# Phase 1 weight loading and splitting at finer grain: half-piece loads, per-row hi/lo split counts, and per-row waits in the projections

A Trainium2 kernel in raw Bass, reviewed for correctness before it was run.

## The reference

~~~python
import jax, jax.numpy as jnp
from jax import lax
import numpy as np
D_MODEL = 1024
BATCH = 1
SEQ = 2048
DEPTH = 1
GRID_W = 64
Q_BLOCK = 128
ROPE_THETA = 10000.0
EPS = 1e-6
D_MIX = D_MODEL
A_HEAD_DIM = 64
A_WIDTH = D_MIX // 2
A_HEADS = A_WIDTH // A_HEAD_DIM
A_KV_HEADS = 2
B_WIDTH = D_MIX - A_WIDTH
B_V_HEAD_DIM = 128
B_HEADS = B_WIDTH // B_V_HEAD_DIM
B_NOPE_DIM = 64
B_ROPE_DIM = 32
B_QK_DIM = B_NOPE_DIM + B_ROPE_DIM
B_Q_RANK = 384
B_KV_RANK = 256
_SIZES = (
    A_WIDTH,
    A_KV_HEADS * A_HEAD_DIM,
    A_KV_HEADS * A_HEAD_DIM,
    A_WIDTH,
    B_Q_RANK,
    B_KV_RANK,
    B_ROPE_DIM,
    B_WIDTH,
)
N_IN = int(sum(_SIZES))
_SPLITS = tuple(int(v) for v in np.cumsum(_SIZES)[:-1])
kernel_name = "hybrid_gqa_mla_parallel_groups"
def rms_norm(x, g):
    xf = x.astype(jnp.float32)
    y = xf * lax.rsqrt(jnp.mean(xf * xf, axis=-1, keepdims=True) + EPS)
    return (y * g.astype(jnp.float32)).astype(x.dtype)
def axial_rope_tables(seq_len, dim):
    rows = seq_len // GRID_W
    row = jnp.repeat(jnp.arange(rows, dtype=jnp.float32), GRID_W)
    col = jnp.tile(jnp.arange(GRID_W, dtype=jnp.float32), rows)
    half = dim // 2
    inv = 1.0 / (ROPE_THETA ** (jnp.arange(0, half, 2, dtype=jnp.float32) / half))
    ang_r = row[:, None] * inv[None, :]
    ang_c = col[:, None] * inv[None, :]
    return jnp.cos(ang_r), jnp.sin(ang_r), jnp.cos(ang_c), jnp.sin(ang_c)
def _rotate(xh, cos, sin):
    x1, x2 = jnp.split(xh, 2, axis=-1)
    return jnp.concatenate([x1 * cos - x2 * sin, x1 * sin + x2 * cos], axis=-1)
def apply_axial_rope(x, tables):
    cr, sr, cc, sc = tables
    xf = x.astype(jnp.float32)
    xr, xc = jnp.split(xf, 2, axis=-1)
    out = jnp.concatenate([_rotate(xr, cr, sr), _rotate(xc, cc, sc)], axis=-1)
    return out.astype(x.dtype)
def blocked_attention(q, k, v):
    bsz, n_heads, s_len, dk = q.shape
    n_kv = k.shape[1]
    grp = n_heads // n_kv
    dv = v.shape[-1]
    nb = s_len // Q_BLOCK
    scale = 1.0 / float(np.sqrt(dk))
    qb = q.reshape(bsz, n_kv, grp, nb, Q_BLOCK, dk).transpose(3, 0, 1, 2, 4, 5)
    def one_block(qblk):
        s = jnp.einsum('bkgqd,bksd->bkgqs', qblk, k).astype(jnp.float32) * scale
        p = jax.nn.softmax(s, axis=-1).astype(v.dtype)
        return jnp.einsum('bkgqs,bksd->bkgqd', p, v)
    out = lax.map(one_block, qb)
    out = out.transpose(1, 0, 4, 2, 3, 5)
    return out.reshape(bsz, s_len, n_heads * dv)
def setup_inputs(seed: int = 0) -> dict:
    key = jax.random.key(seed)
    ks = jax.random.split(key, 16)
    f32 = jnp.float32
    def w(k, shape, fan_in):
        return jax.random.normal(k, shape, f32) * (fan_in ** -0.5)
    def gain(k, shape):
        return 1.0 + 0.02 * jax.random.normal(k, shape, f32)
    return {
        "x": jax.random.normal(ks[0], (BATCH, SEQ, D_MODEL), f32),
        "norm_in": gain(ks[1], (DEPTH, D_MODEL)),
        "w_in": w(ks[2], (DEPTH, D_MODEL, N_IN), D_MODEL),
        "a_q_norm": gain(ks[3], (DEPTH, A_HEAD_DIM)),
        "a_k_norm": gain(ks[4], (DEPTH, A_HEAD_DIM)),
        "b_cq_norm": gain(ks[5], (DEPTH, B_Q_RANK)),
        "b_ckv_norm": gain(ks[6], (DEPTH, B_KV_RANK)),
        "w_uq": w(ks[7], (DEPTH, B_Q_RANK, B_HEADS * B_QK_DIM), B_Q_RANK),
        "w_ukv": w(ks[8], (DEPTH, B_KV_RANK, B_HEADS * (B_NOPE_DIM + B_V_HEAD_DIM)), B_KV_RANK),
        "b_q_norm": gain(ks[9], (DEPTH, B_QK_DIM)),
        "b_k_norm": gain(ks[10], (DEPTH, B_QK_DIM)),
        "w_out": w(ks[11], (DEPTH, D_MIX, D_MODEL), D_MIX),
    }
def reference(x, norm_in, w_in, a_q_norm, a_k_norm, b_cq_norm, b_ckv_norm,
              w_uq, w_ukv, b_q_norm, b_k_norm, w_out):
    bsz, s_len, _ = x.shape
    rope_a = axial_rope_tables(s_len, A_HEAD_DIM)
    rope_b = axial_rope_tables(s_len, B_ROPE_DIM)
    h = x
    for l in range(DEPTH):
        xn = rms_norm(h, norm_in[l])
        proj = jnp.einsum('bsd,dn->bsn', xn, w_in[l])
        a_q, a_k, a_v, a_g, b_cq, b_ckv, b_kr, b_g = jnp.split(proj, _SPLITS, axis=-1)
        q = a_q.reshape(bsz, s_len, A_HEADS, A_HEAD_DIM).transpose(0, 2, 1, 3)
        k = a_k.reshape(bsz, s_len, A_KV_HEADS, A_HEAD_DIM).transpose(0, 2, 1, 3)
        v = a_v.reshape(bsz, s_len, A_KV_HEADS, A_HEAD_DIM).transpose(0, 2, 1, 3)
        q = apply_axial_rope(rms_norm(q, a_q_norm[l]), rope_a)
        k = apply_axial_rope(rms_norm(k, a_k_norm[l]), rope_a)
        y_a = blocked_attention(q, k, v)
        c_q = rms_norm(b_cq, b_cq_norm[l])
        c_kv = rms_norm(b_ckv, b_ckv_norm[l])
        qb = jnp.einsum('bsr,rn->bsn', c_q, w_uq[l]).reshape(bsz, s_len, B_HEADS, B_QK_DIM)
        kvb = jnp.einsum('bsr,rn->bsn', c_kv, w_ukv[l]).reshape(
            bsz, s_len, B_HEADS, B_NOPE_DIM + B_V_HEAD_DIM)
        k_nope, vb = jnp.split(kvb, [B_NOPE_DIM], axis=-1)
        k_rope = jnp.broadcast_to(b_kr[:, :, None, :], (bsz, s_len, B_HEADS, B_ROPE_DIM))
        kb = jnp.concatenate([k_nope, k_rope], axis=-1)
        qb = rms_norm(qb, b_q_norm[l]).transpose(0, 2, 1, 3)
        kb = rms_norm(kb, b_k_norm[l]).transpose(0, 2, 1, 3)
        qb = jnp.concatenate([qb[..., :B_NOPE_DIM],
                              apply_axial_rope(qb[..., B_NOPE_DIM:], rope_b)], axis=-1)
        kb = jnp.concatenate([kb[..., :B_NOPE_DIM],
                              apply_axial_rope(kb[..., B_NOPE_DIM:], rope_b)], axis=-1)
        vb = vb.transpose(0, 2, 1, 3)
        y_b = blocked_attention(qb, kb, vb)
        y = jnp.concatenate([y_a * jax.nn.silu(a_g), y_b * jax.nn.silu(b_g)], axis=-1)
        h = h + jnp.einsum('bsm,md->bsd', y, w_out[l])
    return h
_drawn_inputs = setup_inputs
def setup_inputs(seed=0):
    import zlib
    import numpy as np
    out = dict(_drawn_inputs(seed))
    spreads = {}
    factors = {'norm_in': 8.0,
     'a_q_norm': 8.0,
     'a_k_norm': 8.0,
     'b_cq_norm': 8.0,
     'b_ckv_norm': 8.0,
     'b_q_norm': 8.0,
     'b_k_norm': 8.0}
    for name, (base, spread) in spreads.items():
        noise = np.random.default_rng([zlib.crc32(name.encode()), seed]).standard_normal(out[name].shape)
        drawn = base * np.exp(spread * noise) if base else spread * noise
        out[name] = __import__('jax').numpy.asarray(drawn.astype(out[name].dtype))
    for name, factor in factors.items():
        out[name] = (out[name] * factor).astype(out[name].dtype)
    return out
~~~

## The kernel before

This version passed the check below.

Parts that the change does not touch are left out, as marked.

~~~python
from contextlib import ExitStack
import numpy as np
import concourse.bass as bass
from concourse import mybir
F32 = mybir.dt.float32
F16 = mybir.dt.float16
ALU = mybir.AluOpType
ACT = mybir.ActivationFunctionType
AX = mybir.AxisListType.X
P = 128
SEQ, D = 2048, 1024
EPS = 1e-6
GRID_W, THETA = 64, 10000.0
HA, GA, DA = 8, 2, 64
HB, NOPE, ROPE, DVB = 4, 64, 32, 128
DB = NOPE + ROPE
RQ, RKV = 384, 256
NIN = 2464
KT = D // P
TILES = SEQ // P
PAIRS = TILES // 2
QB = 512
NQ = SEQ // QB
QT = QB // P
CAK, CBQ, CBK, NZ = 512, 640, 1024, 1408
CHUNKS = [128 * c for c in range(5)] + [CBQ + DB * c for c in range(8)]
NZP = CHUNKS[-1] + P
NCH = len(CHUNKS)
PROJ = {"cq": (1280, 384), "ckv": (1664, 288), "aq": (0, 512), "akv": (512, 256), "ag": (768, 512), "bg": (1952, 512)}
PORDER = ["cq", "ckv", "aq", "akv", "ag", "bg"]
def rope_tables():
    rows = SEQ // GRID_W
    row = np.repeat(np.arange(rows, dtype=np.float32), GRID_W)
    col = np.tile(np.arange(GRID_W, dtype=np.float32), rows)
# ... lines 35 to 42 left out
def phase1(nc, x, w_in, w_uq, w_ukv, g_in, g_cq, g_ckv, g_heads, trig, eye, QA, KA, QBd, KBd, VA, VB, G):
    with ExitStack() as ctx:
        sb = lambda n, s, d=F32: ctx.enter_context(nc.sbuf_tensor("p1_" + n, s, d))
        ps = lambda n, s, d=F32: ctx.enter_context(nc.psum_tensor("p1_" + n, s, d))
        sem = lambda n: ctx.enter_context(nc.semaphore("p1_" + n))
# ... lines 48 to 74 left out
        R = sb("R", [P, 2, NZ])
# ... lines 76 to 122 left out
        s_vst = sem("v_stored")
        s_gst = sem("gate_stored")
        RC = 9
        ZST = 12 * 16
        ZG = [(0, 7), (7, 13), (13, 20), (20, 26)]
        xt = x.rearrange("b (t p) d -> (b t) p d", p=P)
        trt = trig.rearrange("(t p) c -> t p c", p=P)
        w3 = w_in.rearrange("l (k p) n -> (l p) k n", p=P)
        pieces = []
        for name in PORDER[0:5] + ["uq", "ukv"] + PORDER[5:]:
            raw = w_raw[:, len(pieces) % 2, :]
            if name in PROJ:
                c0, w = PROJ[name]
                pieces.append((raw[:, 0:KT * w].rearrange("p (k n) -> p k n", k=KT), w3[:, :, c0:c0 + w], gin,
                               w_hi[:, :, c0:c0 + w], w_lo[:, :, c0:c0 + w]))
            elif name == "uq":
                pieces.append((raw[:, 0:3 * 384].rearrange("p (k n) -> p k n", k=3),
                               w_uq.rearrange("l (k p) n -> (l p) k n", p=P), gcq, uq_hi, uq_lo))
            else:
                pieces.append((raw[:, 0:2 * 768].rearrange("p (k n) -> p k n", k=2),
                               w_ukv.rearrange("l (k p) n -> (l p) k n", p=P), gckv, ukv_hi, ukv_lo))
        PIECE = {"cq": 1, "ckv": 2, "aq": 3, "akv": 4, "ag": 5, "uq": 6, "ukv": 7, "bg": 8}
        def loop(eng, body):
            body(0, True, False)
            with eng.Fori(1, PAIRS - 1) as i:
                body(i, False, False)
            body(PAIRS - 1, False, True)
        block = ctx.enter_context(nc.Block())
        @block.sync
        def _(sp):
            sp.dma_start(xin[:, 0, :], xt[0]).then_inc(s_x[0], 16)
            sp.dma_start(gin[:, :], g_in.rearrange("l (k p) -> (l p) k", p=P), allow_slow_non_contiguous=True).then_inc(s_const, 16)
            sp.dma_start(eye32[:, :], eye).then_inc(s_const, 16)
            sp.dma_start(gcq[:, :], g_cq.rearrange("l (k p) -> (l p) k", p=P), allow_slow_non_contiguous=True).then_inc(s_const, 16)
            sp.dma_start(gckv[:, :], g_ckv.rearrange("l (k p) -> (l p) k", p=P), allow_slow_non_contiguous=True).then_inc(s_const, 16)
            for n, (raw, src, gain, hi, lo) in enumerate(pieces):
                if n >= 2:
                    sp.wait_ge(s_whi, n - 1)
                    sp.wait_ge(s_wlo, n - 1)
                sp.dma_start(raw, src).then_inc(s_w[n % 2], 16)
                if n == 1:
                    sp.dma_start(xin[:, 1, :], xt[1]).then_inc(s_x[1], 16)
                    sp.dma_start(trg[:, 0, :], trt[0]).then_inc(s_trig[0], 16)
                    sp.dma_start(gains[:, :], g_heads.partition_broadcast(P)).then_inc(s_gains, 16)
            def tile(i, h, first, last):
                t = i * 2 + h
                if not (last and h == 1):
                    if not (first and h == 0):
                        sp.wait_ge(s_rc, t * RC)
                    sp.dma_start(trg[:, 1 - h, :], trt[t + 1]).then_inc(s_trig[1 - h], 16)
                if not last:
                    sp.wait_ge(s_dx, t * 2 + 2)
                    sp.dma_start(xin[:, h, :], xt[t + 2]).then_inc(s_x[h], 16)
                if h == 0 and not first:
                    sp.wait_ge(s_zt, t * 4)
                    store_z(i - 1)
                sp.wait_ge(s_vhi, t + 1)
                sp.wait_ge(s_vlo, t + 1)
                sp.dma_start(VA[t], va[:, :, :]).then_inc(s_vst, 16)
                sp.dma_start(VB[t], vb[:, :, :]).then_inc(s_vst, 16)
                sp.wait_ge(s_ring, t * 9 + 9)
                sp.dma_start(G[t], g32[:, :]).then_inc(s_gst, 16)
            def store_z(pr):
                for s in range(2):
                    for h2 in range(2):
                        rows = slice(64 * h2, 64 * h2 + 64)
                        sp.dma_start(QA[s].rearrange("(c h) pr r t -> h pr r c t", h=2)[h2, pr],
                                     zT[rows, NCH * s:NCH * s + 4, :]).then_inc(s_zst, 16)
# ... lines 191 to 193 left out
                    sp.dma_start(KBd[s].rearrange("h pr r t -> pr r h t")[pr],
                                 zT[0:DB, NCH * s + 9:NCH * s + 13, :]).then_inc(s_zst, 16)
            loop(sp, lambda i, first, last: [tile(i, h, first, last) for h in range(2)])
            sp.wait_ge(s_zt, TILES * 4)
            store_z(PAIRS - 1)
# ... lines 199 to 208 left out
        def _(act):
            def x_hi(t, h):
# ... lines 211 to 213 left out
                act.wait_ge(s_ax, t * 3 + 1)
                act.activation(st[:, 1:2], st[:, 0:1], ACT.Sqrt, bias=eps[:, :], scale=1.0 / D).then_inc(s_ax, 1)
                act.wait_ge(s_dx, t * 2 + 1)
                if not zero(t):
                    act.wait_ge(s_xtp, t * 2)
                act.activation(xh[:, :], xin[:, h, :], ACT.Copy, scale=st[:, 2:3]).then_inc(s_ax, 1)
            def evac(t, n, *pairs):
                act.wait_ge(s_proj, t * 9 + n + 1)
                for dst, src in pairs:
                    last = act.activation(dst, src, ACT.Copy)
                last.then_inc(s_ring, 1)
            def z_hi(t, h):
                act.wait_ge(s_rc, t * RC + RC)
                if not zero(t):
                    act.wait_ge(s_zp, t * 4)
                act.activation(zh[:, 0:NZ], R[:, h, :], ACT.Copy).then_inc(s_zh, 1)
            def z_evac(t, h, pair):
                for n, (a, b) in enumerate(ZG):
                    act.wait_ge(s_zp, t * 4 + n + 1)
                    if n == 0 and h == 0 and pair is not None:
                        act.wait_ge(s_zst, pair * ZST)
                    act.activation(zT[:, a:b, P * h:P * h + P], trp[n % 3][:, 0:b - a, :], ACT.Copy).then_inc(s_zt, 1)
            def split_hi(n):
                raw, src, gain, hi, lo = pieces[n]
                act.wait_ge(s_w[n % 2], n // 2 * 16 + 16)
                for k in range(raw.shape[1]):
                    op = act.activation(hi[:, k, :], raw[:, k, :], ACT.Copy, scale=gain[:, k:k + 1])
                op.then_inc(s_whi, 1)
            def tile(i, h, first, last):
                t = i * 2 + h
                Rh = R[:, h, :]
                new = first and h == 0
                if not (last and h == 1):
                    x_hi(t + 1, 1 - h)
                if not (first and h == 0):
                    z_hi(t - 1, 1 - h)
                ls = lstat[:, h, :]
                if not (first and h == 0):
                    act.wait_ge(s_dlat, t * 2)
                evac(t, 0, (cq32[:, :], ring[0][:, 0:RQ]))
                evac(t, 1, (ckv32[:, :], ring[1][:, 0:RKV + ROPE]))
                act.wait_ge(s_ring, t * 9 + 2)
                act.activation(junk[:, 0:RQ], cq32[:, :], ACT.Square, accum_out=ls[:, 0:1]).then_inc(s_lat, 1)
                act.activation(junk[:, RQ:RQ + RKV], ckv32[:, 0:RKV], ACT.Square, accum_out=ls[:, 1:2]).then_inc(s_lat, 1)
                act.wait_ge(s_lat, t * 5 + 2)
                act.activation(ls[:, 2:3], ls[:, 0:1], ACT.Sqrt, bias=eps[:, :], scale=1.0 / RQ).then_inc(s_lat, 1)
                act.activation(ls[:, 3:4], ls[:, 1:2], ACT.Sqrt, bias=eps[:, :], scale=1.0 / RKV).then_inc(s_lat, 1)
                if new:
                    split_hi(3)
                act.wait_ge(s_dlat, t * 2 + 1)
                if not (first and h == 0):
                    act.wait_ge(s_ltp, t * 2)
                act.activation(lat_hi[:, 0:RQ], cq32[:, :], ACT.Copy, scale=ls[:, 4:5])
                act.activation(lat_hi[:, RQ:], ckv32[:, 0:RKV], ACT.Copy, scale=ls[:, 5:6]).then_inc(s_lat, 1)
                evac(t, 2, (Rh[:, 0:512], ring[2][:, :]))
                if new:
                    split_hi(4)
                if not (first and h == 0):
                    act.wait_ge(s_vlo, t)
                evac(t, 3, (Rh[:, CAK:CBQ], ring[0][:, 0:128]), (va32[:, :], ring[0][:, 128:256]))
                if new:
                    split_hi(5)
                    split_hi(6)
                if not (first and h == 0):
                    act.wait_ge(s_gst, t * 16)
                evac(t, 4, (g32[:, 0:512], ring[1][:, :]))
                kb = Rh[:, CBK:NZ].rearrange("p (h d) -> p h d", d=DB)
                act.activation(kb[:, :, NOPE:DB], ckv32[:, RKV:RKV + ROPE].unsqueeze(1).to_broadcast([P, HB, ROPE]), ACT.Copy)
# ... lines 282 to 297 left out
                act.activation(va[:, :, DA:2 * DA], va32[:, :].rearrange("p (g d) -> p g d", d=DA), ACT.Copy)
                act.activation(vb[:, :, DVB:2 * DVB], vb32[:, :, :], ACT.Copy).then_inc(s_vhi, 1)
                act.wait_ge(s_hsum, t * 2 + 2)
                act.activation(rstat[:, 1, 0:10], rstat[:, 0, 0:10], ACT.Sqrt, bias=eps[:, :], scale=1.0 / DA)
                act.activation(rstat[:, 1, 10:18], rstat[:, 0, 10:18], ACT.Sqrt, bias=eps[:, :], scale=1.0 / DB).then_inc(s_hdev, 1)
                act.wait_ge(s_proj, t * 9 + 9)
                act.activation(g32[:, 512:], ring[2][:, :], ACT.Copy).then_inc(s_ring, 1)
            act.wait_ge(s_const, 64)
            act.activation(ident[:, :], eye32[:, :], ACT.Copy).then_inc(s_ident, 1)
            act.wait_ge(s_eps, 1)
            x_hi(0, 0)
            for n in range(3):
                split_hi(n)
            loop(act, lambda i, first, last: [tile(i, h, first, last) for h in range(2)])
            z_hi(TILES - 1, 1)
            z_evac(TILES - 1, 1, None)
        @block.vector
        def _(dve):
            def x_rstd(t, h):
                dve.wait_ge(s_ax, t * 3 + 2)
                dve.reciprocal(stat[:, h, 2:3], stat[:, h, 1:2]).then_inc(s_dx, 1)
            def x_lo(t, h):
                dve.wait_ge(s_dx, t * 2 + 1)
                dve.wait_ge(s_ax, t * 3 + 3)
                if not zero(t):
                    dve.wait_ge(s_xtp, t * 2)
                dve.scalar_tensor_tensor(out=xl[:, :], in0=xin[:, h, :], scalar=stat[:, h, 2:3], in1=xh[:, :],
                                         op0=ALU.mult, op1=ALU.subtract).then_inc(s_dx, 1)
            def xt_evac(t, h):
                for s in range(2):
                    dve.wait_ge(s_xtp, t * 2 + s + 1)
                    dve.tensor_copy(xT[:, h, s], xtp[s][:, :, :]).then_inc(s_xt, 1)
            def z_lo(t, h):
                dve.wait_ge(s_zh, t + 1)
                if not zero(t):
                    dve.wait_ge(s_zp, t * 4)
                dve.tensor_tensor(zl[:, 0:NZ], R[:, h, :], zh[:, 0:NZ], ALU.subtract).then_inc(s_zl, 1)
            def split_lo(n):
                raw, src, gain, hi, lo = pieces[n]
                dve.wait_ge(s_whi, n + 1)
                for k in range(raw.shape[1]):
                    op = dve.scalar_tensor_tensor(out=lo[:, k, :], in0=raw[:, k, :], scalar=gain[:, k:k + 1],
                                                  in1=hi[:, k, :], op0=ALU.mult, op1=ALU.subtract)
                op.then_inc(s_wlo, 1)
            def tile(i, h, first, last):
                t = i * 2 + h
                Rh = R[:, h, :]
                if not (last and h == 1):
                    x_rstd(t + 1, 1 - h)
                if not (first and h == 0):
                    z_lo(t - 1, 1 - h)
                if not (last and h == 1):
                    x_lo(t + 1, 1 - h)
                ls = lstat[:, h, :]
                dve.wait_ge(s_lat, t * 5 + 4)
                dve.reciprocal(ls[:, 4:6], ls[:, 2:4]).then_inc(s_dlat, 1)
                if first and h == 0:
                    split_lo(3)
                dve.wait_ge(s_dlat, t * 2 + 1)
                dve.wait_ge(s_lat, t * 5 + 5)
                dve.scalar_tensor_tensor(out=lat_lo[:, 0:RQ], in0=cq32[:, :], scalar=ls[:, 4:5], in1=lat_hi[:, 0:RQ],
                                         op0=ALU.mult, op1=ALU.subtract)
                dve.scalar_tensor_tensor(out=lat_lo[:, RQ:], in0=ckv32[:, 0:RKV], scalar=ls[:, 5:6], in1=lat_hi[:, RQ:],
                                         op0=ALU.mult, op1=ALU.subtract).then_inc(s_dlat, 1)
                dve.wait_ge(s_ltp, t * 2 + 1)
                dve.tensor_copy(latT[:, 0:6, :], trp[0][:, 0:6, :])
                dve.wait_ge(s_ltp, t * 2 + 2)
                dve.tensor_copy(latT[:, 6:10, :], trp[1][:, 0:4, :]).then_inc(s_lt, 1)
                if first and h == 0:
                    for n in range(4, 8):
# ... lines 368 to 375 left out
                dve.wait_ge(s_vhi, t + 1)
                dve.tensor_tensor(va[:, :, 0:DA], va32[:, :].rearrange("p (g d) -> p g d", d=DA), va[:, :, DA:2 * DA], ALU.subtract)
                dve.tensor_tensor(vb[:, :, 0:DVB], vb32[:, :, :], vb[:, :, DVB:2 * DVB], ALU.subtract).then_inc(s_vlo, 1)
                dve.wait_ge(s_hdev, t + 1)
                for a, b, n in ((0, 10, DA), (10, 18, DB)):
                    dve.tensor_scalar(rstat[:, 3, a:b], rstat[:, 0, a:b], 1.0 / n, EPS, ALU.mult, ALU.add)
                dve.reciprocal(rstat[:, 2, :], rstat[:, 1, :]).then_inc(s_rc, 1)
                dve.wait_ge(s_rc, t * RC + 1)
                dve.tensor_tensor(rstat[:, 4, :], rstat[:, 2, :], rstat[:, 3, :], ALU.mult).then_inc(s_rc, 1)
                dve.wait_ge(s_rc, t * RC + 2)
                dve.scalar_tensor_tensor(out=rstat[:, 5, :], in0=rstat[:, 4, :], scalar=-0.5, in1=rstat[:, 2, :],
                                         op0=ALU.mult, op1=ALU.mult).then_inc(s_rc, 1)
                dve.wait_ge(s_rc, t * RC + 3)
                dve.scalar_tensor_tensor(out=rstat[:, 2, :], in0=rstat[:, 5, :], scalar=1.5, in1=rstat[:, 2, :],
                                         op0=ALU.add, op1=ALU.mult).then_inc(s_rc, 1)
                dve.wait_ge(s_rc, t * RC + 4)
                ra = Rh[:, 0:CBQ].rearrange("p (h d) -> p h d", d=DA)
                rb = Rh[:, CBQ:].rearrange("p (h d) -> p h d", d=DB)
                dve.tensor_tensor(ra, ra, rstat[:, 2, 0:10].unsqueeze(2).to_broadcast([P, 10, DA]), ALU.mult)
                dve.tensor_tensor(rb, rb, rstat[:, 2, 10:18].unsqueeze(2).to_broadcast([P, 8, DB]), ALU.mult).then_inc(s_rc, 1)
                dve.wait_ge(s_rc, t * RC + 5)
                if first and h == 0:
                    dve.wait_ge(s_gains, 16)
                dve.tensor_tensor(Rh, Rh, gains[:, :], ALU.mult).then_inc(s_rc, 1)
                dve.wait_ge(s_rc, t * RC + 6)
                dve.wait_ge(s_trig[h], i * 16 + 16)
# ... lines 402 to 404 left out
                for r, t2, nh, c0, w in parts:
# ... lines 406 to 409 left out
                    for f in range(2):
                        last_op = dve.tensor_tensor(tv[:, :, :, f, :], rv[:, :, :, 1 - f, :],
                                                    sv[:, :, f, :].unsqueeze(1).to_broadcast([P, nh, 2, c]), ALU.mult)
                last_op.then_inc(s_rc, 1)
                dve.wait_ge(s_rc, t * RC + 7)
                for r, t2, nh, c0, w in parts:
                    last_op = dve.tensor_tensor(r, r, tr[:, c0:c0 + w].unsqueeze(1).to_broadcast([P, nh, w]), ALU.mult)
                last_op.then_inc(s_rc, 1)
                dve.wait_ge(s_rc, t * RC + 8)
                for r, t2, nh, c0, w in parts:
                    last_op = dve.tensor_tensor(r, r, t2, ALU.add)
                last_op.then_inc(s_rc, 1)
            dve.memset(eps[:, :], EPS).then_inc(s_eps, 1)
            x_rstd(0, 0)
            x_lo(0, 0)
            xt_evac(0, 0)
            dve.wait_ge(s_const, 64)
            for n in range(3):
                split_lo(n)
            loop(dve, lambda i, first, last: [tile(i, h, first, last) for h in range(2)])
            z_lo(TILES - 1, 1)
        @block.tensor
        def _(pe):
            def project(t, n, w, terms, new):
                if not (new and n < 3):
                    pe.wait_ge(s_ring, t * 9 + n - 2)
                for m, (a, b) in enumerate(terms):
                    last = pe.matmul(ring[n % 3][:, 0:w], a, b, start=(m == 0), stop=(m == len(terms) - 1))
                last.then_inc(s_proj, 1)
            def proj_in(t, h, name, n, new):
                c0, w = PROJ[name]
                if new:
                    pe.wait_ge(s_whi, PIECE[name])
                    pe.wait_ge(s_wlo, PIECE[name])
                cols = slice(c0, c0 + w)
                terms = []
                for k in range(KT):
                    terms += [(xT[:, h, 0, k, :], w_hi[:, k, cols]), (xT[:, h, 0, k, :], w_lo[:, k, cols]),
                              (xT[:, h, 1, k, :], w_hi[:, k, cols])]
                project(t, n, w, terms, new)
            def transpose_x(t, h):
                for s, src in enumerate((xh, xl)):
                    if s == 0:
                        pe.wait_ge(s_ax, t * 3 + 3)
                    else:
                        pe.wait_ge(s_dx, t * 2 + 2)
                    if not zero(t):
                        pe.wait_ge(s_xt, t * 2 - 1 + s)
                    for k in range(KT):
                        last = pe.transpose(xtp[s][:, k, :], src[:, k * P:(k + 1) * P], ident[:, :])
                    last.then_inc(s_xtp, 1)
            def transpose_latents(t, new):
                pe.wait_ge(s_lat, t * 5 + 5)
                pe.wait_ge(s_dlat, t * 2 + 2)
                if not new:
                    pe.wait_ge(s_lt, t)
                for b, (c0, nk) in enumerate(((0, 3), (RQ, 2))):
                    for s, src in enumerate((lat_hi, lat_lo)):
                        for k in range(nk):
                            last = pe.transpose(trp[b][:, s * nk + k, :], src[:, c0 + k * P:c0 + (k + 1) * P], ident[:, :])
                    last.then_inc(s_ltp, 1)
            def transpose_z(t, after, groups):
# ... lines 472 to 475 left out
                for n in groups:
# ... lines 477 to 479 left out
                    if n == 3:
                        pe.wait_ge(s_zt, t * 4 + 1)
                    for j in range(a, b):
                        c0 = CHUNKS[j % NCH]
                        src = zh if j < NCH else zl
                        last = pe.transpose(trp[n % 3][:, j - a, :], src[:, c0:c0 + P], ident[:, :])
                    last.then_inc(s_zp, 1)
            def tile(i, h, first, last):
                t = i * 2 + h
                new = first and h == 0
                pe.wait_ge(s_xt, t * 2 + 2)
                proj_in(t, h, "cq", 0, new)
                proj_in(t, h, "ckv", 1, new)
                proj_in(t, h, "aq", 2, new)
                if not new:
                    if not (first and h == 1):
                        pe.wait_ge(s_zt, t * 4 - 4)
                proj_in(t, h, "akv", 3, new)
                transpose_latents(t, new)
                proj_in(t, h, "ag", 4, new)
                pe.wait_ge(s_lt, t + 1)
                if new:
                    pe.wait_ge(s_whi, PIECE["ukv"])
                    pe.wait_ge(s_wlo, PIECE["ukv"])
                terms = []
                for k in range(3):
                    terms += [(latT[:, k, :], uq_hi[:, k, :]), (latT[:, k, :], uq_lo[:, k, :]), (latT[:, 3 + k, :], uq_hi[:, k, :])]
                project(t, 5, 384, terms, new)
                for n in range(2):
                    cols = slice(384 * n, 384 * n + 384)
                    terms = []
                    for k in range(2):
                        terms += [(latT[:, 6 + k, :], ukv_hi[:, k, cols]), (latT[:, 6 + k, :], ukv_lo[:, k, cols]),
                                  (latT[:, 8 + k, :], ukv_hi[:, k, cols])]
                    project(t, 6 + n, 384, terms, new)
                if not new:
                    transpose_z(t - 1, t + 1, (0, 1, 2))
                if not (last and h == 1):
                    transpose_x(t + 1, 1 - h)
                if not new:
                    transpose_z(t - 1, t + 1, (3,))
                proj_in(t, h, "bg", 8, new)
            pe.wait_ge(s_ident, 1)
            pe.wait_ge(s_ones, 4)
            transpose_x(0, 0)
            loop(pe, lambda i, first, last: [tile(i, h, first, last) for h in range(2)])
            transpose_z(TILES - 1, None, (0, 1, 2, 3))
def zero(t):
    return isinstance(t, int) and t == 0
def x_count(t, h):
    return (t - h) * 8 + 16
def phase2(nc, QA, KA, QBd, KBd, VA, VB, YA, YB, w_out, w_raw):
    STEPS = 8
    HALF = 3 * STEPS
    N = SEQ // QB * HB
    N32, NP = 4, 12
    MPAIRS = 8
    LEAD = 10
    PV_HALVES = [1, 2, 1, 2, 2, 1, 3, 2] + [3, 2, 3, 3, 2, 2, 3, 3] + [2, 2, 2, 2, 1, 1, 2, 1]
    PV_CARRY = 9
    COPY_AT = {5: -1, 11: 0, 18: 1}
    TURN_AT = {6: 1, 14: 2, 22: 3}
    KW = 2 * QB
    ONE = 64.0
    with ExitStack() as ctx:
        sb = lambda n, s, d=F32: ctx.enter_context(nc.sbuf_tensor("p2_" + n, s, d))
        ps = lambda n, s, d=F32: ctx.enter_context(nc.psum_tensor("p2_" + n, s, d))
        sem = lambda n: ctx.enter_context(nc.semaphore("p2_" + n))
# ... lines 548 to 601 left out
        UNITS = [(0, "a"), (1, "a"), (0, "b")]
# ... lines 603 to 622 left out
        def _(sp):
            def load_q(i, pos):
                g, kind = UNITS[pos]
                if kind == "a":
                    for s, dsts in ((0, (qa_hh[g][0:64, :], qa_hh[g][64:128, :])), (1, (qa_lm[g][0:64, :],))):
                        src = QA[s].rearrange("(g h) (q two) r t -> g (h q) r two t", g=GA, two=2)[g, i]
                        for dst in dsts:
                            sp.dma_start(dst.rearrange("r (two t) -> r two t", two=2), src).then_inc(s_q[pos], 16)
                else:
                    for dst, s, r0, r1 in ((qb_1[0:96, :], 0, 0, 96), (qb_1[96:128, :], 0, 0, 32),
                                           (qb_2[0:64, :], 0, 32, 96), (qb_2[64:128, :], 1, 0, 64),
                                           (qb_3[0:32, :], 1, 64, 96), (qb_3[64:96, :], 1, 64, 96)):
                        src = QBd[s].rearrange("h (q two) r t -> (h q) r two t", two=2)[i]
                        sp.dma_start(dst.rearrange("r (two t) -> r two t", two=2), src[r0:r1]).then_inc(s_q[pos], 16)
            def load_kb(h):
                for dst, s, r0, r1 in ((kb_1[0:96, :], 0, 0, 96), (kb_1[96:128, :], 1, 0, 32),
                                       (kb_2[0:64, :], 1, 32, 96), (kb_2[64:128, :], 0, 0, 64),
                                       (kb_3[0:32, :], 0, 64, 96), (kb_3[64:96, :], 0, 64, 96)):
                    src = KBd[s, h].rearrange("pr r t -> r pr t")[r0:r1]
                    sp.dma_start(dst.rearrange("r (pr t) -> r pr t", pr=PAIRS), src).then_inc(s_kb, 16)
            def load_bm(i, h):
                sp.dma_start(kb_m[:, :].rearrange("r (pr t) -> r pr t", pr=PAIRS),
# ... lines 645 to 649 left out
            def store_y(i, pos):
                sp.wait_ge(s_y, y_before(i, pos) + (2 if pos < 2 else 1))
                g, kind = UNITS[pos]
                if kind == "a":
# ... lines 654 to 689 left out
        def _(pool):
# ... lines 691 to 694 left out
            def unit(i, pos, first):
# ... lines 696 to 708 left out
                pool.tensor_tensor(yout[:, pos % 2, :, 0:w], src, rden[:, :].unsqueeze(2).to_broadcast([P, QT, w]),
                                   ALU.mult).then_inc(s_y, 1)
            def lo(i, s, first):
                n = i * HALF + s
                pool.wait_ge(s_hi, n + 1)
                if not (first and s < NP):
                    pool.wait_ge(s_pv, n + 1 - NP)
                pool.tensor_tensor(pl[:, s % NP, :, :].rearrange("p a b -> p (a b)"), p32[:, s % N32, :],
                                   ph[:, s % NP, :, :].rearrange("p a b -> p (a b)"), ALU.subtract).then_inc(s_lop, 1)
            def body(i, first, last):
                for s in range(1, HALF, 2):
# ... lines 720 to 726 left out
        def _(act):
            def copy_acc(i, pos, first):
                act.wait_ge(s_pv, i * HALF + pos * STEPS + STEPS)
                if not first:
                    act.wait_ge(s_y, y_before(i, pos))
                act.activation(acc_sb[:, :, :].rearrange("p (b j) c -> p b j c", b=2), accv, ACT.Copy).then_inc(s_acc, 1)
            def step(i, s, first):
                n = i * HALF + s
# ... lines 735 to 738 left out
                act.activation(p32[:, s % N32, :], st[:, s % 2, :, :].rearrange("p a b -> p (a b)"), ACT.Exp,
                               scale=scale).then_inc(s_exp, 1)
                act.wait_ge(s_exp, n + 1)
                if not (first and s < NP):
                    act.wait_ge(s_pv, n + 1 - NP)
                act.activation(ph[:, s % NP, :, :].rearrange("p a b -> p (a b)"), p32[:, s % N32, :], ACT.Copy).then_inc(s_hi, 1)
            def body(i, first, last):
                for s in range(HALF):
# ... lines 747 to 752 left out
        def _(dve):
# ... lines 754 to 759 left out
            def max_done(u, upar):
                dve.wait_ge(s_red, (u + 1) * MPAIRS)
                dve.tensor_reduce(rowmax[:, upar, :], part[:, upar, :].rearrange("p (j k) -> p j k", k=4), AX, ALU.max).then_inc(s_md, 1)
                dve.wait_ge(s_md, u * 3 + 1)
                dve.tensor_scalar(mpair[:, upar, :, 0], rowmax[:, upar, :], -1.0 / ONE, None, ALU.mult).then_inc(s_md, 1)
                dve.wait_ge(s_md, u * 3 + 2)
                dve.scalar_tensor_tensor(out=mpair[:, upar, :, 1], in0=rowmax[:, upar, :], scalar=-1.0 / ONE,
                                         in1=mpair[:, upar, :, 0], op0=ALU.mult, op1=ALU.subtract).then_inc(s_md, 1)
            def rows(u, pos):
                g, kind = UNITS[pos]
# ... lines 770 to 772 left out
                else:
                    dve.tensor_copy(qb_3[32:34, :], mx[32:34, 0, :])
                    dve.tensor_copy(qb_3[96:98, :], mx[96:98, 0, :]).then_inc(s_mr, 1)
            def lo(i, s, first):
                n = i * HALF + s
                dve.wait_ge(s_hi, n + 1)
                if not (first and s < NP):
                    dve.wait_ge(s_pv, n + 1 - NP)
                dve.tensor_tensor(pl[:, s % NP, :, :].rearrange("p a b -> p (a b)"), p32[:, s % N32, :],
                                  ph[:, s % NP, :, :].rearrange("p a b -> p (a b)"), ALU.subtract).then_inc(s_lo, 1)
            def denominator(i, pos, first):
                dve.wait_ge(s_acc, i * 3 + pos + 1)
# ... lines 785 to 926 left out
def phase3(nc, x, w_raw, YA, YB, G, out):
    WS = 64.0
    with ExitStack() as ctx:
        sb = lambda n, s, d=F32: ctx.enter_context(nc.sbuf_tensor("p3_" + n, s, d))
        ps = lambda n, s, d=F32: ctx.enter_context(nc.psum_tensor("p3_" + n, s, d))
        sem = lambda n: ctx.enter_context(nc.semaphore("p3_" + n))
# ... lines 933 to 1002 left out
        def _(act):
# ... lines 1004 to 1008 left out
            def split_hi(c):
                for k in range(KT // 2):
                    ks, cols = slice(2 * k, 2 * k + 2), slice(c * 512, (c + 1) * 512)
                    act.activation(w_hi[:, ks, cols], w_raw[:, ks, cols], ACT.Copy, scale=WS).then_inc(s_whi, 1)
            split_hi(0)
            silu(0, 0, 0, True)
            def tile(t, h, i, first, last):
                act.wait_ge(s_yg, t * 2 + 2)
                if not (first and h == 0):
                    act.wait_ge(s_tp, t * 2)
                act.activation(yh[:, :], yg[:, h, :], ACT.Copy).then_inc(s_yh, 1)
                if first and h == 0:
                    split_hi(1)
                if not (last and h == 1):
                    silu(t + 1, 1 - h, i if h == 0 else i + 1, first and h == 0)
                for s in range(2):
                    act.wait_ge(s_tp, t * 2 + s + 1)
                    if not first:
                        act.wait_ge(s_po, t * 2 - 2)
                    act.activation(yT[:, h, s], tp[s][:, :, :], ACT.Copy).then_inc(s_yt, 1)
            loop(act, tile)
        @block.vector
        def _(dve):
            def gate(t, h, i, early):
                dve.wait_ge(s_y[h], i * 48 + 48)
                dve.wait_ge(s_sg, t + 1)
                if not early:
                    dve.wait_ge(s_yh, t - 1)
                    dve.wait_ge(s_yl, t - 1)
                dve.tensor_tensor(yg[:, h, 0:512], ya[:, h].rearrange("p h d -> p (h d)"), sg[:, h, 0:512], ALU.mult).then_inc(s_yg, 1)
                dve.tensor_tensor(yg[:, h, 512:], yb[:, h].rearrange("p h d -> p (h d)"), sg[:, h, 512:], ALU.mult).then_inc(s_yg, 1)
            def residual(t, h, i, early):
                for c in range(2):
# ... lines 1042 to 1046 left out
                    dve.scalar_tensor_tensor(out=res[:, h, cols], in0=po[h][c][:, :], scalar=1.0 / WS, in1=xr[:, h, cols],
                                             op0=ALU.mult, op1=ALU.add).then_inc(s_res, 1)
            def split_lo(c):
                for k in range(KT // 2):
                    ks, cols = slice(2 * k, 2 * k + 2), slice(c * 512, (c + 1) * 512)
                    dve.wait_ge(s_whi, c * (KT // 2) + k + 1)
                    dve.scalar_tensor_tensor(out=w_lo[:, ks, cols], in0=w_raw[:, ks, cols], scalar=WS,
                                             in1=w_hi[:, ks, cols], op0=ALU.mult, op1=ALU.subtract).then_inc(s_wlo, 1)
            split_lo(0)
            gate(0, 0, 0, True)
            def tile(t, h, i, first, last):
                dve.wait_ge(s_yh, t + 1)
                if not (first and h == 0):
                    dve.wait_ge(s_tp, t * 2)
                dve.tensor_tensor(yl[:, :], yg[:, h, :], yh[:, :], ALU.subtract).then_inc(s_yl, 1)
                if first and h == 0:
                    split_lo(1)
# ... lines 1064 to 1070 left out
        def _(pe):
            def turn(t, first):
                for s, src in enumerate((yh, yl)):
                    pe.wait_ge(s_yh if s == 0 else s_yl, t + 1)
                    if not first:
                        pe.wait_ge(s_yt, t * 2 - 1 + s)
# ... lines 1077 to 1079 left out
            def tile(t, h, i, first, last):
                pe.wait_ge(s_yt, t * 2 + 2)
                for c in range(2):
# ... lines 1083 to 1085 left out
                    for k in range(KT):
                        if first and h == 0 and k % 2 == 0:
                            pe.wait_ge(s_wlo, c * (KT // 2) + k // 2 + 1)
                        for m, (s, w) in enumerate(((0, w_hi), (0, w_lo), (1, w_hi))):
                            mm = pe.matmul(po[h][c][:, :], yT[:, h, s, k, :], w[:, k, cols],
# ... lines 1091 to 1097 left out
def layer(nc, x, w_in, w_uq, w_ukv, g_in, g_cq, g_ckv, g_heads, trig, eye, w_out, out):
    dram = lambda n, s, d=F16: nc.dram_tensor("scratch_" + n, s, d, kind="Internal").ap()
    QA = dram("qa", [2, HA, PAIRS, DA, 2 * P])
    KA = dram("ka", [2, GA, PAIRS, DA, 2 * P])
    QBd = dram("qb", [2, HB, PAIRS, DB, 2 * P])
    KBd = dram("kb", [2, HB, PAIRS, DB, 2 * P])
    VA = dram("va", [TILES, P, GA, 2 * DA + 1])
    VB = dram("vb", [TILES, P, HB, 2 * DVB + 1])
    G = dram("g", [TILES, P, D], F32)
    YA = dram("ya", [GA, HB, TILES, P, DA], F32)
    YB = dram("yb", [HB, TILES, P, DVB], F32)
    phase1(nc, x, w_in, w_uq, w_ukv, g_in, g_cq, g_ckv, g_heads, trig, eye, QA, KA, QBd, KBd, VA, VB, G)
    with nc.sbuf_tensor("w_out_raw", [P, KT, D], F32) as w_raw:
        phase2(nc, QA, KA, QBd, KBd, VA, VB, YA, YB, w_out, w_raw)
        phase3(nc, x, w_raw, YA, YB, G, out)
def kernel(**inputs):
# ... lines 1114 to 1124 left out
    for name, v in named.items():
        arrays[f"in_{name}"] = v
        args.append(nc.dram_tensor(f"in_{name}", v.shape, mybir.dt.from_np(v.dtype), kind="ExternalInput").ap())
    args.append(nc.dram_tensor("out_0", (1, SEQ, D), F32, kind="ExternalOutput").ap())
# ... lines 1129 to 1132 left out
~~~

## The change

The change shortens the start of phase 1, where the projections wait for whole weight pieces to be loaded and split into high and low fp16 parts. Each piece is loaded as two DMAs so that the split can begin on its first half. The scalar and vector engines count every contraction row on `s_whi` and `s_wlo`, and the tensor engine waits row by row in the first tile. The trig and gain loads move behind later pieces so that early weights get the queue first.

~~~diff
--- before.py
+++ after.py
@@ -140,9 +140,15 @@
                                w_uq.rearrange("l (k p) n -> (l p) k n", p=P), gcq, uq_hi, uq_lo))
             else:
                 pieces.append((raw[:, 0:2 * 768].rearrange("p (k n) -> p k n", k=2),
                                w_ukv.rearrange("l (k p) n -> (l p) k n", p=P), gckv, ukv_hi, ukv_lo))
-        PIECE = {"cq": 1, "ckv": 2, "aq": 3, "akv": 4, "ag": 5, "uq": 6, "ukv": 7, "bg": 8}
+        PIECE = {"cq": 0, "ckv": 1, "aq": 2, "akv": 3, "ag": 4, "uq": 5, "ukv": 6, "bg": 7}
+        depth = [piece[0].shape[1] for piece in pieces]
+        rows_before = [sum(depth[:n]) for n in range(len(pieces) + 1)]
+        halves_before = lambda n: 2 * (n // 2)
+        def half(n, b):
+            m = (depth[n] + 1) // 2
+            return slice(0, m) if b == 0 else slice(m, depth[n])
         def loop(eng, body):
             body(0, True, False)
             with eng.Fori(1, PAIRS - 1) as i:
                 body(i, False, False)
@@ -156,13 +162,15 @@
             sp.dma_start(gcq[:, :], g_cq.rearrange("l (k p) -> (l p) k", p=P), allow_slow_non_contiguous=True).then_inc(s_const, 16)
             sp.dma_start(gckv[:, :], g_ckv.rearrange("l (k p) -> (l p) k", p=P), allow_slow_non_contiguous=True).then_inc(s_const, 16)
             for n, (raw, src, gain, hi, lo) in enumerate(pieces):
                 if n >= 2:
-                    sp.wait_ge(s_whi, n - 1)
-                    sp.wait_ge(s_wlo, n - 1)
-                sp.dma_start(raw, src).then_inc(s_w[n % 2], 16)
+                    sp.wait_ge(s_whi, rows_before[n - 1])
+                    sp.wait_ge(s_wlo, rows_before[n - 1])
+                for b in range(2):
+                    sp.dma_start(raw[:, half(n, b), :], src[:, half(n, b), :]).then_inc(s_w[n % 2], 16)
                 if n == 1:
                     sp.dma_start(xin[:, 1, :], xt[1]).then_inc(s_x[1], 16)
+                if n == 3:
                     sp.dma_start(trg[:, 0, :], trt[0]).then_inc(s_trig[0], 16)
                     sp.dma_start(gains[:, :], g_heads.partition_broadcast(P)).then_inc(s_gains, 16)
             def tile(i, h, first, last):
                 t = i * 2 + h
@@ -234,12 +242,12 @@
                         act.wait_ge(s_zst, pair * ZST)
                     act.activation(zT[:, a:b, P * h:P * h + P], trp[n % 3][:, 0:b - a, :], ACT.Copy).then_inc(s_zt, 1)
             def split_hi(n):
                 raw, src, gain, hi, lo = pieces[n]
-                act.wait_ge(s_w[n % 2], n // 2 * 16 + 16)
-                for k in range(raw.shape[1]):
-                    op = act.activation(hi[:, k, :], raw[:, k, :], ACT.Copy, scale=gain[:, k:k + 1])
-                op.then_inc(s_whi, 1)
+                for b in range(2):
+                    act.wait_ge(s_w[n % 2], (halves_before(n) + b + 1) * 16)
+                    for k in range(depth[n])[half(n, b)]:
+                        act.activation(hi[:, k, :], raw[:, k, :], ACT.Copy, scale=gain[:, k:k + 1]).then_inc(s_whi, 1)
             def tile(i, h, first, last):
                 t = i * 2 + h
                 Rh = R[:, h, :]
                 new = first and h == 0
@@ -333,13 +341,12 @@
                     dve.wait_ge(s_zp, t * 4)
                 dve.tensor_tensor(zl[:, 0:NZ], R[:, h, :], zh[:, 0:NZ], ALU.subtract).then_inc(s_zl, 1)
             def split_lo(n):
                 raw, src, gain, hi, lo = pieces[n]
-                dve.wait_ge(s_whi, n + 1)
-                for k in range(raw.shape[1]):
-                    op = dve.scalar_tensor_tensor(out=lo[:, k, :], in0=raw[:, k, :], scalar=gain[:, k:k + 1],
-                                                  in1=hi[:, k, :], op0=ALU.mult, op1=ALU.subtract)
-                op.then_inc(s_wlo, 1)
+                for k in range(depth[n]):
+                    dve.wait_ge(s_whi, rows_before[n] + k + 1)
+                    dve.scalar_tensor_tensor(out=lo[:, k, :], in0=raw[:, k, :], scalar=gain[:, k:k + 1],
+                                             in1=hi[:, k, :], op0=ALU.mult, op1=ALU.subtract).then_inc(s_wlo, 1)
             def tile(i, h, first, last):
                 t = i * 2 + h
                 Rh = R[:, h, :]
                 if not (last and h == 1):
@@ -429,25 +436,27 @@
             loop(dve, lambda i, first, last: [tile(i, h, first, last) for h in range(2)])
             z_lo(TILES - 1, 1)
         @block.tensor
         def _(pe):
-            def project(t, n, w, terms, new):
+            def weights(piece, k):
+                pe.wait_ge(s_whi, rows_before[PIECE[piece]] + k + 1)
+                pe.wait_ge(s_wlo, rows_before[PIECE[piece]] + k + 1)
+            def project(t, n, w, piece, steps, new):
                 if not (new and n < 3):
                     pe.wait_ge(s_ring, t * 9 + n - 2)
-                for m, (a, b) in enumerate(terms):
-                    last = pe.matmul(ring[n % 3][:, 0:w], a, b, start=(m == 0), stop=(m == len(terms) - 1))
+                for k, terms in enumerate(steps):
+                    if new:
+                        weights(piece, k)
+                    for m, (a, b) in enumerate(terms):
+                        last = pe.matmul(ring[n % 3][:, 0:w], a, b, start=(k == 0 and m == 0),
+                                         stop=(k == len(steps) - 1 and m == len(terms) - 1))
                 last.then_inc(s_proj, 1)
             def proj_in(t, h, name, n, new):
                 c0, w = PROJ[name]
-                if new:
-                    pe.wait_ge(s_whi, PIECE[name])
-                    pe.wait_ge(s_wlo, PIECE[name])
                 cols = slice(c0, c0 + w)
-                terms = []
-                for k in range(KT):
-                    terms += [(xT[:, h, 0, k, :], w_hi[:, k, cols]), (xT[:, h, 0, k, :], w_lo[:, k, cols]),
-                              (xT[:, h, 1, k, :], w_hi[:, k, cols])]
-                project(t, n, w, terms, new)
+                steps = [[(xT[:, h, 0, k, :], w_hi[:, k, cols]), (xT[:, h, 0, k, :], w_lo[:, k, cols]),
+                          (xT[:, h, 1, k, :], w_hi[:, k, cols])] for k in range(KT)]
+                project(t, n, w, name, steps, new)
             def transpose_x(t, h):
                 for s, src in enumerate((xh, xl)):
                     if s == 0:
                         pe.wait_ge(s_ax, t * 3 + 3)
@@ -497,22 +506,16 @@
                 proj_in(t, h, "akv", 3, new)
                 transpose_latents(t, new)
                 proj_in(t, h, "ag", 4, new)
                 pe.wait_ge(s_lt, t + 1)
-                if new:
-                    pe.wait_ge(s_whi, PIECE["ukv"])
-                    pe.wait_ge(s_wlo, PIECE["ukv"])
-                terms = []
-                for k in range(3):
-                    terms += [(latT[:, k, :], uq_hi[:, k, :]), (latT[:, k, :], uq_lo[:, k, :]), (latT[:, 3 + k, :], uq_hi[:, k, :])]
-                project(t, 5, 384, terms, new)
+                steps = [[(latT[:, k, :], uq_hi[:, k, :]), (latT[:, k, :], uq_lo[:, k, :]), (latT[:, 3 + k, :], uq_hi[:, k, :])]
+                         for k in range(3)]
+                project(t, 5, 384, "uq", steps, new)
                 for n in range(2):
                     cols = slice(384 * n, 384 * n + 384)
-                    terms = []
-                    for k in range(2):
-                        terms += [(latT[:, 6 + k, :], ukv_hi[:, k, cols]), (latT[:, 6 + k, :], ukv_lo[:, k, cols]),
-                                  (latT[:, 8 + k, :], ukv_hi[:, k, cols])]
-                    project(t, 6 + n, 384, terms, new)
+                    steps = [[(latT[:, 6 + k, :], ukv_hi[:, k, cols]), (latT[:, 6 + k, :], ukv_lo[:, k, cols]),
+                              (latT[:, 8 + k, :], ukv_hi[:, k, cols])] for k in range(2)]
+                    project(t, 6 + n, 384, "ukv", steps, new)
                 if not new:
                     transpose_z(t - 1, t + 1, (0, 1, 2))
                 if not (last and h == 1):
                     transpose_x(t + 1, 1 - h)
~~~

## The check

The check is the build for the chip, then a run in the instruction-level simulator with its race detector on. The run must end, and the outputs must be finite and agree with the reference within bounds. The ways it can end:

A. it passes
B. a data race: two accesses to the same memory (SBUF, PSUM or DRAM) that nothing orders, a PSUM bank conflict among them
C. a semaphore race: a wait that different increments can meet, or an increment or clear that is not ordered with a wait and can change what the wait sees
D. deadlock or hang: instructions wait on each other for ever, whether the build finds the cycle, the simulator stops, or the run times out
E. NaN or inf turns up in an output or on the way
F. wrong values: finite, but they differ from the reference by more than the check allows
G. a read of memory that was never written or still holds another tile's data, or an access out of bounds
H. the build refuses the kernel: no space, an operand or instruction that the hardware rules do not allow, or a check of the builder such as low-precision accumulation
I. the chip stops the program with an error

## The review, before the run

**Load semaphore `s_w` (most risk).** The sync engine now issues `sp.dma_start(raw[:, half(n, b), :], src[:, half(n, b), :]).then_inc(s_w[n % 2], 16)` for b = 0 and b = 1. No wait stands between them, so both halves are in flight on one semaphore.

The scalar engine waits `(halves_before(n) + b + 1) * 16`. This gives 16 then 32 for n = 0 and 1, 48 then 64 for n = 2 and 3, 80/96 for n = 4 and 5, and 112/128 for n = 6 and 7. The second value of each pair is the sum of everything issued so far, so it is sound.

The first value is a partial count. At n = 0 a count of 16 may be ten engine completions of half 0 plus six of half 1, or all of half 1. The Trainium skill's "DMA: Bandwidth & Descriptors" says a DMA's 16 increments come from independent engines. It also says two in-flight DMAs sharing one semaphore can satisfy a threshold before the first has landed, and that one queue does not order completions.

So `act.wait_ge(s_w[0], 16)` can be met by different increments. The reads of `raw[:, 0:4, :]` after it are not ordered behind half 0. The same holds for the b = 0 wait of all eight pieces.

The old code had one load per wait here. Piece n+2 on the same parity was issued only after piece n had been split. Elsewhere in the visible code, shared DMA semaphores are waited at their full sum: `s_const` at 64, `s_zst` at `pair * ZST`, `s_y[h]` at 48 per trip. Loads in flight together get their own semaphores (`s_x[0/1]`, `s_trig[0/1]`). The new wait breaks that pattern.

**Raw buffer reuse.** Depths are 8,8,8,8,8,3,2,8 and `rows_before` is 0,8,16,24,32,40,43,45,53. For piece n, sync waits both split counts to `rows_before[n - 1]`, which covers pieces 0..n-2. Piece n-2 is the last user of that slot. Safe.

**Split counts.** The scalar engine increments `s_whi` once per row in piece order. The vector engine waits `rows_before[n] + k + 1` and increments `s_wlo` once per row. The two halves of `half` cover each depth exactly: 4+4, 2+1, 1+1. Each of these semaphores has one in-order producer. Safe.

**Tensor engine waits.** `PIECE` is now zero-based and matches the list order, with uq at 5 and ukv at 6. Row k waits for exactly its own hi and lo. The second ukv projection repeats waits already met. Later tiles skip them, since `new` is true only for tile 0.

**Accumulation.** `start` is set only at k = 0, m = 0 and `stop` only on the last term. Term order is unchanged, `s_proj` still rises once per projection, and ring waits are unchanged. Numerics are the same.

**Deadlock.** Trig and gains now follow piece 3, whose issue needs 16 on both split counts. Those rows come from pieces 0 and 1, split before either engine enters its loop. `xin[:, 1]` is still loaded at n == 1. Pieces 5 to 7 need 32, 40 and 43 rows, the same dependencies as before. No new cycle appears.

**Shapes and build.** Slices on the middle dimension of the rearranged views keep the last dimension contiguous and the partitions in dim 0. Slicing a Python `range` with a slice is valid.

**Unseen lines.** Some sections are left out, including one that presumably holds `split_hi(7)`. The change touches none of them, and its interface is unchanged.

The least trusted place is the b = 0 wait in `split_hi`. If the detector took DMAs of one queue as completing in order, the version would pass. The separate semaphores for `xin`, `trg` and the weight slots suggest it does not. It could also report the raw-buffer access itself, but the ambiguous wait is the root.

A 12%, B 9%, C 74%, D 2%, E 1%, F 0.5%, G 0.5%, H 1%, I 0%.

Forecast: C

## The result

The version failed with a semaphore race.

~~~text
SemaphoreRace: Activation (I-308) waits for semaphore $106 p1_w_loaded0 >= 16, which can be met by SP (I-57) (incremented it to 16) and also by SP (I-58) (incremented it to 32): on hardware the wait may pass after either.
~~~

## The repair

A later version passed the same check. Against the failing version:

~~~diff
--- before.py
+++ after.py
@@ -85,19 +85,19 @@
         vb = sb("vb", [P, HB, 2 * DVB + 1], F16)
         g32 = sb("g32", [P, D])
         ring = [ps(f"ring{i}", [P, 512]) for i in range(3)]
         xtp = [ps(f"xtp{i}", [P, KT, P], F16) for i in range(2)]
         trp = [ps(f"trp{i}", [P, KT, P], F16) for i in range(3)]
         s_const = sem("const_loaded")
         s_gains = sem("gains_loaded")
         s_x = [sem("x_loaded0"), sem("x_loaded1")]
         s_trig = [sem("trig_loaded0"), sem("trig_loaded1")]
-        s_w = [sem("w_loaded0"), sem("w_loaded1")]
+        s_w = [[sem(f"w{r}_half{b}_loaded") for b in range(2)] for r in range(4)]
         s_whi = sem("w_hi_split")
         s_wlo = sem("w_lo_split")
         s_ident = sem("ident_ready")
         s_eps = sem("eps_ready")
         s_ones = sem("ones_ready")
         s_ax = sem("act_x_chain")
         s_dx = sem("dve_x")
         s_xtp = sem("xT_in_psum")
         s_xt = sem("xT_in_sbuf")
@@ -122,60 +122,67 @@
         s_vlo = sem("v_lo")
         s_vst = sem("v_stored")
         s_gst = sem("gate_stored")
         RC = 9
         ZST = 12 * 16
         ZG = [(0, 7), (7, 13), (13, 20), (20, 26)]
         xt = x.rearrange("b (t p) d -> (b t) p d", p=P)
         trt = trig.rearrange("(t p) c -> t p c", p=P)
         w3 = w_in.rearrange("l (k p) n -> (l p) k n", p=P)
-        pieces = []
+        pieces, slots, turns = [], [], []
         for name in PORDER[0:5] + ["uq", "ukv"] + PORDER[5:]:
-            raw = w_raw[:, len(pieces) % 2, :]
             if name in PROJ:
                 c0, w = PROJ[name]
-                pieces.append((raw[:, 0:KT * w].rearrange("p (k n) -> p k n", k=KT), w3[:, :, c0:c0 + w], gin,
+                slot = sum(1 for r in slots if r < 2) % 2
+                raw = w_raw[:, slot, 0:KT * w]
+                pieces.append((raw.rearrange("p (k n) -> p k n", k=KT), w3[:, :, c0:c0 + w], gin,
                                w_hi[:, :, c0:c0 + w], w_lo[:, :, c0:c0 + w]))
             elif name == "uq":
-                pieces.append((raw[:, 0:3 * 384].rearrange("p (k n) -> p k n", k=3),
+                slot, raw = 2, zT[:, 0:9, :].rearrange("p a b -> p (a b)").bitcast(F32)
+                pieces.append((raw.rearrange("p (k n) -> p k n", k=3),
                                w_uq.rearrange("l (k p) n -> (l p) k n", p=P), gcq, uq_hi, uq_lo))
             else:
-                pieces.append((raw[:, 0:2 * 768].rearrange("p (k n) -> p k n", k=2),
+                slot, raw = 3, zT[:, 9:21, :].rearrange("p a b -> p (a b)").bitcast(F32)
+                pieces.append((raw.rearrange("p (k n) -> p k n", k=2),
                                w_ukv.rearrange("l (k p) n -> (l p) k n", p=P), gckv, ukv_hi, ukv_lo))
+            turns.append(slots.count(slot))
+            slots.append(slot)
         PIECE = {"cq": 0, "ckv": 1, "aq": 2, "akv": 3, "ag": 4, "uq": 5, "ukv": 6, "bg": 7}
         depth = [piece[0].shape[1] for piece in pieces]
         rows_before = [sum(depth[:n]) for n in range(len(pieces) + 1)]
-        halves_before = lambda n: 2 * (n // 2)
+        LOADS = [0, 1, 5, 6, 2, 3, 4, 7]
         def half(n, b):
             m = (depth[n] + 1) // 2
             return slice(0, m) if b == 0 else slice(m, depth[n])
         def loop(eng, body):
             body(0, True, False)
             with eng.Fori(1, PAIRS - 1) as i:
                 body(i, False, False)
             body(PAIRS - 1, False, True)
         block = ctx.enter_context(nc.Block())
         @block.sync
         def _(sp):
             sp.dma_start(xin[:, 0, :], xt[0]).then_inc(s_x[0], 16)
             sp.dma_start(gin[:, :], g_in.rearrange("l (k p) -> (l p) k", p=P), allow_slow_non_contiguous=True).then_inc(s_const, 16)
             sp.dma_start(eye32[:, :], eye).then_inc(s_const, 16)
             sp.dma_start(gcq[:, :], g_cq.rearrange("l (k p) -> (l p) k", p=P), allow_slow_non_contiguous=True).then_inc(s_const, 16)
             sp.dma_start(gckv[:, :], g_ckv.rearrange("l (k p) -> (l p) k", p=P), allow_slow_non_contiguous=True).then_inc(s_const, 16)
-            for n, (raw, src, gain, hi, lo) in enumerate(pieces):
-                if n >= 2:
-                    sp.wait_ge(s_whi, rows_before[n - 1])
-                    sp.wait_ge(s_wlo, rows_before[n - 1])
+            for n in LOADS:
+                raw, src, gain, hi, lo = pieces[n]
+                if turns[n] > 0:
+                    before = max(m for m in range(n) if slots[m] == slots[n])
+                    sp.wait_ge(s_whi, rows_before[before + 1])
+                    sp.wait_ge(s_wlo, rows_before[before + 1])
                 for b in range(2):
-                    sp.dma_start(raw[:, half(n, b), :], src[:, half(n, b), :]).then_inc(s_w[n % 2], 16)
+                    sp.dma_start(raw[:, half(n, b), :], src[:, half(n, b), :]).then_inc(s_w[slots[n]][b], 16)
                 if n == 1:
                     sp.dma_start(xin[:, 1, :], xt[1]).then_inc(s_x[1], 16)
-                if n == 3:
+                if n == 4:
                     sp.dma_start(trg[:, 0, :], trt[0]).then_inc(s_trig[0], 16)
                     sp.dma_start(gains[:, :], g_heads.partition_broadcast(P)).then_inc(s_gains, 16)
             def tile(i, h, first, last):
                 t = i * 2 + h
                 if not (last and h == 1):
                     if not (first and h == 0):
                         sp.wait_ge(s_rc, t * RC)
                     sp.dma_start(trg[:, 1 - h, :], trt[t + 1]).then_inc(s_trig[1 - h], 16)
                 if not last:
@@ -238,19 +245,19 @@
             def z_evac(t, h, pair):
                 for n, (a, b) in enumerate(ZG):
                     act.wait_ge(s_zp, t * 4 + n + 1)
                     if n == 0 and h == 0 and pair is not None:
                         act.wait_ge(s_zst, pair * ZST)
                     act.activation(zT[:, a:b, P * h:P * h + P], trp[n % 3][:, 0:b - a, :], ACT.Copy).then_inc(s_zt, 1)
             def split_hi(n):
                 raw, src, gain, hi, lo = pieces[n]
                 for b in range(2):
-                    act.wait_ge(s_w[n % 2], (halves_before(n) + b + 1) * 16)
+                    act.wait_ge(s_w[slots[n]][b], turns[n] * 16 + 16)
                     for k in range(depth[n])[half(n, b)]:
                         act.activation(hi[:, k, :], raw[:, k, :], ACT.Copy, scale=gain[:, k:k + 1]).then_inc(s_whi, 1)
             def tile(i, h, first, last):
                 t = i * 2 + h
                 Rh = R[:, h, :]
                 new = first and h == 0
                 if not (last and h == 1):
                     x_hi(t + 1, 1 - h)
                 if not (first and h == 0):
~~~

## Which parts matter

Each of these was run through the same check:

- only the part of the repair at lines 131 to 144 (from `pieces = []`) of the failing version: failed with a semaphore race, as before

## Why

**The fault.** The change loads each weight piece as two halves counted on one semaphore. The sync engine runs `sp.dma_start(raw[:, half(n, b), :], src[:, half(n, b), :]).then_inc(s_w[n % 2], 16)` for b = 0 and b = 1, with no wait between the two. The scalar engine then waits for the first half alone with `act.wait_ge(s_w[n % 2], (halves_before(n) + b + 1) * 16)`.

**The message, worked out.** On `s_w[0]` the thresholds are 16 and 32 for piece 0, 48 and 64 for piece 2, 80 and 96 for piece 4, and 112 and 128 for piece 6. Only piece 0 with b = 0 waits for 16, so I-308 is the first wait inside `split_hi(0)`. The first two increments of `p1_w_loaded0` are the two halves of piece 0. These are I-57, which took it to 16, and I-58, which took it to 32.

Both loads can be in flight when the wait runs, and nothing orders their completions. A value of 16 can therefore come from half 0, from half 1, or from a mixture of the two. The `hi` copies after the wait read half 0, which the wait does not prove has landed.

The b = 1 wait stands at the total of everything issued on that semaphore so far, so it does prove arrival. By the same arithmetic the b = 0 wait is ambiguous for all eight pieces. The tool text names only the first.

The version before the change was clean here. Each piece was one load with one increment of 16. The next load on the same parity was held behind `sp.wait_ge(s_whi, n - 1)`, so one load per semaphore was in flight.

**The repair.** Three lines work together:

- `s_w = [[sem(f"w{r}_half{b}_loaded") for b in range(2)] for r in range(4)]` makes one semaphore per slot and half.
- `.then_inc(s_w[slots[n]][b], 16)` has each half count on its own semaphore.
- `act.wait_ge(s_w[slots[n]][b], turns[n] * 16 + 16)` waits for that half's own total.

A slot's next load still waits for `rows_before[before + 1]` on `s_whi` and `s_wlo`. That count is reached only after the scalar engine has waited for both halves of the earlier load. So each semaphore has at most one load in flight, and each threshold can be met in one way only. This is a cure: the wait now proves that the bytes read after it have landed.

**What has nothing to do with it.** Placing the uq and ukv staging in `zT`, the `LOADS` order and the move of the trig and gain loads to `n == 4` address start-up time or buffer use. The part at lines 131 to 144, which holds that staging together with `slots` and `turns`, was run alone and failed with a semaphore race as before. The `slots` and `turns` lists index the semaphore lines; they also pick the raw buffer and decide when the sync engine waits before reusing a slot, but alone they do not change the semaphores.

**A smaller repair, not run.** Keep the two raw buffers, make `s_w` two by two, increment `s_w[n % 2][b]` and wait for `n // 2 * 16 + 16`. The existing wait on `rows_before[n - 1]` already holds each reuse behind the split of piece n - 2. Waiting for the full total before either half would also be sound by the same count, but it gives up the overlap.

**Not settled.** The semaphore lines were not run without the rest of the repair. The message of the partial run is not printed, so whether it names the same instructions is not shown.

## On a chip

It could do harm on a chip: the Trainium skill's "DMA: Bandwidth & Descriptors" reports that two DMAs in flight on one semaphore let a wait pass before the earlier one had fully landed, with stale data read on trn2. Here the scalar engine could form `hi` rows from bytes of `raw` that have not arrived, giving wrong or less exact weights with no error. This rests on that page and the code; no chip run of this kernel is shown.

## The review in hindsight

The review was right in both cause and letter. The deciding step was to take the two thresholds of each pair apart: the second "is the sum of everything issued so far, so it is sound", while the first "is a partial count" with both halves already in flight. It worked this out for n = 0, and the tool names exactly that wait, `p1_w_loaded0 >= 16`.

Comparing with the old code, where one load per parity was in flight, and with the other shared DMA waits that it lists, which stand at full sums, backed the step. It also judged the ambiguous wait to be the root ahead of the raw-buffer access, which matches what was reported. The row counts it closed as safe, such as 32, 40 and 43 for pieces 5 to 7, hold when recomputed.

## What to carry to other kernels

When one DMA is split into several so that work can start early, list which loads can be in flight on each semaphore at every wait. Where no wait stands between the loads, a threshold below the total that can have been issued by then does not say which load has landed, and issue order on one queue does not help. Give each load in flight its own semaphore, or wait for the full sum. Then check that a semaphore's next load is held until the earlier one has been waited for, and separately that the buffer it overwrites has been read.
